# A change to a kernel

A Trainium2 kernel in Tile. Each change is traced through the code before it is run; then its result is given, and at the end why.

## The inputs

From the reference program:

~~~python
D_MODEL = 2048
BATCH = 1
SEQ = 256
DEPTH = 1
GRID_W = 64
PLE_DIM = 256
D_ATTN = D_MODEL // 2
D_CONV = D_MODEL - D_ATTN
N_HEADS = 8
HEAD_DIM = D_ATTN // N_HEADS
N_CONV_GROUPS = 8
CONV_W = 3
WIN_ROWS_MAX = 8
WIN_COLS = 16
D_FF = 5632
RMS_EPS = 1e-6
D_IN = 3 * D_ATTN + 3 * D_CONV
kernel_name = 'hybrid_natten_shortconv_macaron_block'
_first_inputs = setup_inputs
_narrow_inputs = setup_inputs
~~~

The reference program's inputs, by name, type and shape:

~~~text
x: float32 [1, 256, 2048]
p: float32 [1, 1, 256, 256]
ffn1_norm: float32 [1, 2048]
ffn1_wg: float32 [1, 2048, 5632]
ffn1_wu: float32 [1, 2048, 5632]
ffn1_wd: float32 [1, 5632, 2048]
mix_norm: float32 [1, 2048]
w_in: float32 [1, 2048, 6144]
rpb: float32 [1, 8, 15, 31]
conv_w: float32 [1, 3, 1024]
conv_b: float32 [1, 1024]
attn_out_norm: float32 [1, 1024]
conv_out_norm: float32 [1, 1024]
w_out: float32 [1, 2048, 2048]
ffn2_norm: float32 [1, 2048]
ffn2_wg: float32 [1, 2048, 5632]
ffn2_wu: float32 [1, 2048, 5632]
ffn2_wd: float32 [1, 5632, 2048]
ple_norm: float32 [1, 2048]
ple_w_gate: float32 [1, 2048, 2048]
ple_w_proj: float32 [1, 256, 2048]
final_norm: float32 [2048]
~~~

## The kernel

This version passes the check below.

~~~python
from collections import deque
from contextlib import ExitStack
from functools import partial
from itertools import chain
import concourse.bass as bass
import concourse.tile as tile
from concourse import mybir
from concourse.masks import make_identity
from concourse._compat import with_exitstack
F32 = mybir.dt.float32
F32R = mybir.dt.float32r
BF16 = mybir.dt.bfloat16
AF = mybir.ActivationFunctionType
ALU = mybir.AluOpType
AX = mybir.AxisListType
PSUM = bass.MemoryType.PSUM
P = 128
D = 2048
DFF = 5632
KT = D // P
NC = D // 512
SEQ = 256
EPS = 1e-6
SCALE = 128.0 ** -0.5
NWARM = 9
COL = dict(ffn1=0, mix=16, ffn2=32, ple=48, attn=64, conv=72, cb=80, cw=88)
NCOL = 112
@with_exitstack
def block_kernel(ctx, tc, x, xT, pT, cols, fin, bias, mask,
                 wg1, ws1, wu1, wd1, win, wout, wg2, ws2, wu2, wd2, wpg, wpp, out):
    nc = tc.nc
    cpool = ctx.enter_context(tc.tile_pool(name="const", bufs=1))
    wpool = ctx.enter_context(tc.tile_pool(name="weights", bufs=1))
    work = ctx.enter_context(tc.tile_pool(name="work", bufs=2))
    small = ctx.enter_context(tc.tile_pool(name="small", bufs=4))
    psum = ctx.enter_context(tc.tile_pool(name="psum", bufs=2, space=PSUM))
    def act(out, in_, func=AF.Copy, **kw):
        nc.scalar.activation(out=out, in_=in_, func=func, **kw)
    stt = nc.vector.scalar_tensor_tensor
    tt = nc.vector.tensor_tensor
    def f(ap):
        return ap.bitcast(F32)
    col = cpool.tile([P, NCOL], F32, name="col")
    nc.sync.dma_start(out=col, in_=cols)
    ident = cpool.tile([P, P], F32, name="ident")
    make_identity(nc, ident)
    warm = cpool.tile([P, 1], F32, name="warm")
    nc.gpsimd.memset(warm, 1.0)
    act(warm, warm, AF.Silu)
    warm2 = work.tile([P, 512], BF16, tag="junk", name="warm2", bufs=1)
    nc.vector.memset(warm2, 0.0)
    wps = psum.tile([P, 512], F32, tag="tr", name="warm_ps")
    for i in range(NWARM):
        nc.tensor.matmul(wps, lhsT=warm2[:, 0:P], rhs=warm2, start=i == 0, stop=i == NWARM - 1)
    mhalf = cpool.tile([P, 8], F32, name="mhalf")
    nc.gpsimd.memset(mhalf, -0.5)
    h = [cpool.tile([P, D], F32, name=f"h{t}") for t in range(2)]
    aTh = [cpool.tile([P, 4, SEQ], F32R, name=f"aTh{c}") for c in range(4)]
    aTl = [cpool.tile([P, 4, SEQ], F32R, name=f"aTl{c}") for c in range(4)]
    banks = dict(wide=True, unit=0, tr=0)
    def tr_ps(name):
        banks["tr"] += 1
        tag = "pb" if banks["wide"] and banks["tr"] % 2 else "tr"
        return psum.tile([P, 512], F32, tag=tag, name=name)
    def unit_ps(name, wide=True):
        banks["unit"] += 1
        tag = "pa" if wide and banks["unit"] % 2 else "mm"
        return [psum.tile([P, 512], F32, tag=tag, name=f"{name}_{t}") for t in range(2)]
    def big(j, name):
        return (work.tile([P, 4, SEQ], F32R, tag=f"gh{j}", name=name + "h", bufs=1),
                work.tile([P, 4, SEQ], F32R, tag=f"gl{j}", name=name + "l", bufs=1))
    def wk(name):
        return work.tile([P, 512], F32, tag="wk", name=name, bufs=WK)
    WK = 10
    HELD = 6
    def raw_tile(name):
        return wpool.tile([P, 1024], F32, tag="raw", name=f"raw_{name}", bufs=6)
    def fetch(src, name):
        raw = raw_tile(name)
        nc.sync.dma_start(out=raw, in_=src)
        return raw
    def split(raw, name, parts=1):
        hi = wpool.tile([P, 1024], F32R, tag="whi", name=f"whi_{name}", bufs=HELD)
        lo = wpool.tile([P, 1024], F32R, tag="wlo", name=f"wlo_{name}", bufs=HELD)
        n = 1024 // parts
        for i in range(parts):
            sl = slice(i * n, (i + 1) * n)
            act(hi[:, sl], raw[:, sl])
            tt(out=lo[:, sl], in0=raw[:, sl], in1=f(hi[:, sl]), op=ALU.subtract)
        return hi, lo
    def mm3(ps, xh, xl, wh, wl, first, last):
        nc.tensor.matmul(ps, lhsT=xh, rhs=wh, start=first, stop=False)
        nc.tensor.matmul(ps, lhsT=xh, rhs=wl, start=False, stop=False)
        nc.tensor.matmul(ps, lhsT=xl, rhs=wh, start=False, stop=last)
    queue = deque()
    def pump(n=1):
        for _ in range(min(n, len(queue))):
            queue.popleft()()
    def products(ps, x, k, w, kk, last):
        for j in range(2):
            for t in range(2):
                tsl = slice(t * P, (t + 1) * P)
                mm3(ps[t], x[0][:, k + j, tsl], x[1][:, k + j, tsl],
                    w[0][:, j * 512:(j + 1) * 512], w[1][:, j * 512:(j + 1) * 512],
                    kk + j == 0, kk + j == last)
    def unit(w, n, name, lhs, flush_at=None):
        ps = unit_ps(name)
        ng = len(lhs)
        for g in range(ng):
            if g == flush_at:
                pump(len(queue))
            for s in range(2):
                nm = f"{name}_{g}_{s}"
                wt = split(fetch(w[n, g][:, s * 1024:(s + 1) * 1024], nm), nm)
                products(ps, lhs[g], 2 * s, wt, g * 4 + 2 * s, ng * 4 - 1)
                pump()
        return ps
    def unit_items(w, n, name, lhs, done, wide=False, early=None, late=None):
        st = {}
        ng = len(lhs)
        def prep(g, s):
            nm = f"{name}_{g}_{s}"
            src = w[n, g][:, s * 1024:(s + 1) * 1024]
            if early is not None:
                out = early(g, s, nm, src)
            else:
                out = split(fetch(src, nm), nm)
            if late is not None:
                late(g, s)
            return out
        def run(g, s, wt):
            if "ps" not in st:
                banks["wide"] = wide
                st["ps"] = unit_ps(name, wide)
            products(st["ps"], lhs[g], 2 * s, wt, g * 4 + 2 * s, ng * 4 - 1)
            due = min(1, len(queue))
            if g == ng - 1 and s == 1:
                done(st["ps"])
            pump(due)
        for g in range(ng):
            for s in range(2):
                yield 1, partial(prep, g, s), partial(run, g, s)
    def drive(items):
        bb = nc.cur_bb.bb
        first = len(bb.instructions)
        held = 0
        todo = deque()
        def run_one():
            cost, data, run = todo.popleft()
            run(data)
            return cost
        for cost, prep, run in items:
            while held + cost > HELD:
                held -= run_one()
            todo.append((cost, prep() if prep is not None else None, run))
            held += cost
        while todo:
            run_one()
        prev = {}
        for ins in list(bb.instructions)[first:]:
            e = ins.engine
            if e in prev:
                tc.add_manual_dep(ins, prev[e], mybir.DependencyInfo(
                    mybir.DependencyClass.NoSync, mybir.DependencyReason.DATA),
                    reason="program order")
            prev[e] = ins.name
    aT = list(zip(aTh, aTl))
    def split_ps(ps, hi, lo):
        act(hi, ps)
        tt(out=lo, in0=ps, in1=f(hi), op=ALU.subtract)
    stats = {}
    nslot = {}
    def square_stat(which, i, t, o=None, n=512):
        if o is None:
            o = i * 512
        if (which, t) not in stats:
            stats[which, t] = small.tile([P, 5], F32, tag=f"ss{t}", name=f"ss_{which}_{t}", bufs=2)
            nslot[which, t] = 0
        nslot[which, t] += 1
        junk = work.tile([P, 512], F32, tag="junk", name=f"junk_{which}_{i}_{t}", bufs=1)
        act(junk[:, 0:n], h[t][:, o:o + n], AF.Square, accum_out=stats[which, t][:, i:i + 1])
    def rstd_of(which, only=None):
        nm = f"{which}_{only}"
        tsel = (0, 1) if only is None else (only,)
        n = len(tsel)
        s = small.tile([P, n], F32, tag="sm", name=f"sm_{nm}")
        for i, t in enumerate(tsel):
            nc.vector.tensor_reduce(out=s[:, i:i + 1], in_=stats[which, t][:, 0:nslot[which, t]],
                                    op=ALU.add, axis=AX.X)
        s2 = small.tile([P, n], F32, tag="sm2", name=f"sm2_{nm}")
        nc.vector.tensor_scalar(out=s2, in0=s, scalar1=1.0 / D, scalar2=EPS,
                                op0=ALU.mult, op1=ALU.add)
        r = small.tile([P, n], F32, tag="rstd", name=f"rstd_{nm}", bufs=4)
        nc.gpsimd.tensor_tensor(out=r, in0=s2, in1=mhalf[:, 0:n], op=ALU.pow)
        return r
    def next_aT(which, c, p):
        ps = tr_ps(f"trh_{which}_{c}_{p}")
        for kk in range(2):
            k = p * 2 + kk
            for t in range(2):
                nc.tensor.transpose(ps[:, kk * 256 + t * P:kk * 256 + (t + 1) * P],
                                    h[t][:, c * 512 + k * P:c * 512 + (k + 1) * P], ident)
        for kk in range(2):
            k = p * 2 + kk
            g = col[:, COL[which] + c * 4 + k:COL[which] + c * 4 + k + 1]
            act(aTh[c][:, k, :], ps[:, kk * 256:(kk + 1) * 256], scale=g)
            stt(out=aTl[c][:, k, :], in0=ps[:, kk * 256:(kk + 1) * 256], scalar=g,
                in1=f(aTh[c][:, k, :]), op0=ALU.mult, op1=ALU.subtract)
            if which == "ffn2":
                keep(c, k, ps[:, kk * 256:(kk + 1) * 256], g)
    def finish_chunk(which, c):
        for p in range(2):
            queue.append(partial(next_aT, which, c, p))
        if which == "ffn2" and c < 2:
            for p in range(2):
                queue.append(partial(factors, which, c, p))
        for t in range(2):
            square_stat(which, c, t)
    xraw = {}
    full = {}
    def keep(c, k, src, g):
        p = k // 2
        if (c, p) not in full:
            full[c, p] = wk(f"a{c}_{p}")
        act(full[c, p][:, (k % 2) * SEQ:(k % 2 + 1) * SEQ], src, scale=g)
    def load_xT(c, k0, n):
        if c not in xraw:
            xraw[c] = work.tile([P, 4, SEQ], F32, tag="y", name=f"xT_{c}", bufs=2)
        raw = xraw[c]
        nc.sync.dma_start(out=raw[:, k0:k0 + n, :],
                          in_=xT[c].rearrange("p (k s) -> p k s", k=4)[:, k0:k0 + n, :])
        for k in range(k0, k0 + n):
            g = col[:, c * 4 + k:c * 4 + k + 1]
            act(aTh[c][:, k, :], raw[:, k, :], scale=g)
            stt(out=aTl[c][:, k, :], in0=raw[:, k, :], scalar=g, in1=f(aTh[c][:, k, :]),
                op0=ALU.mult, op1=ALU.subtract)
            keep(c, k, raw[:, k, :], g)
    def load_x(g):
        if g in (1, 2):
            t = g - 1
            nc.sync.dma_start(out=h[t], in_=x[t * P:(t + 1) * P, :])
            for c in range(4):
                square_stat("ffn1", c, t)
    def transpose_pair(z, p, name):
        ps = tr_ps(f"{name}_{p}")
        for kk in range(2):
            for t in range(2):
                nc.tensor.transpose(ps[:, kk * 256 + t * P:kk * 256 + (t + 1) * P],
                                    z[t][:, (p * 2 + kk) * P:(p * 2 + kk + 1) * P], ident)
        return ps.rearrange("p (k s) -> p k s", k=2)
    def pair_major(z, p, name, dst):
        hi, lo = dst
        tp = transpose_pair(z, p, name)
        split_ps(tp, hi[:, 2 * p:2 * p + 2, :], lo[:, 2 * p:2 * p + 2, :])
    SF = []
    homes = dict(ffn1=("v", "g2", "g3", "y"), ffn2=("v", "y", "g2", "g3"))
    pairs = dict(v=("vh", "vl"), y=("y", "y"), g2=("gh2", "gl2"), g3=("gh3", "gl3"))
    def factors(nm, c, p):
        if c == 0 and p == 0:
            del SF[:]
        if p == 0:
            tags = pairs[homes[nm][c]]
            SF.append([work.tile([P, 4, 2, P], F32R, tag=tags[i], name=f"{nm}s{'hl'[i]}{c}",
                                 bufs=2 if tags[i] == "y" else 1) for i in range(2)])
        sh, sl = SF[c]
        a = full.pop((c, p))
        a11, a21, a12, a22 = [a[:, i * P:(i + 1) * P] for i in range(4)]
        v = wk(f"{nm}sv{c}_{p}").rearrange("p (i s) -> p i s", i=4)
        tt(out=v[:, 0], in0=a21, in1=a22, op=ALU.subtract)
        tt(out=v[:, 2], in0=a21, in1=a11, op=ALU.subtract)
        tt(out=v[:, 1], in0=a22, in1=v[:, 2], op=ALU.subtract)
        tt(out=v[:, 3], in0=a12, in1=v[:, 1], op=ALU.subtract)
        act(sh[:, :, p], v)
        tt(out=sl[:, :, p], in0=v, in1=f(sh[:, :, p]), op=ALU.subtract)
    def aux(i, k):
        c, j = k // 2, k % 2
        return SF[c][0][:, i - 1, j, :], SF[c][1][:, i - 1, j, :]
    def quad(r, o, k):
        c, j = k // 2, (k % 2) * 2 + o
        return aTh[c][:, j, r * P:(r + 1) * P], aTl[c][:, j, r * P:(r + 1) * P]
    class Pair:
        def __init__(self, nm, w, i, gate):
            self.nm, self.w, self.i, self.gate = f"{nm}s{i}", w, i, gate
        def mm(self, q, x, w, k):
            xh, xl = x
            mm3(self.q[q], xh, xl, w[0], w[1], k == 0, k == 7)
        def prep(self, n):
            nm = f"{self.nm}_{n}"
            w = self.w[self.i]
            if n < 8:
                r = [fetch(w[n, h_], f"{nm}_{h_}") for h_ in range(2)]
                b12, b21, b11, b22 = [r[h_][:, j * 512:(j + 1) * 512]
                                      for h_ in range(2) for j in range(2)]
                tt(out=b12, in0=b12, in1=b22, op=ALU.add)
                tt(out=b11, in0=b12, in1=b11, op=ALU.add)
                tt(out=b22, in0=b11, in1=b21, op=ALU.add)
                return [split(r[h_], f"{nm}_{h_}") for h_ in range(2)]
            k0 = 2 * (n - 8)
            t1 = raw_tile(f"{nm}_t")
            nc.sync.dma_start(out=t1.rearrange("p (k c) -> p k c", k=2),
                              in_=w[k0:k0 + 2, 0, :, 0:512].rearrange("k p c -> p k c"))
            rs = [fetch(w[k0, 1], f"{nm}_0"), fetch(w[k0 + 1, 1], f"{nm}_1")]
            for d in range(2):
                sl = slice(d * 512, (d + 1) * 512)
                tt(out=t1[:, sl], in0=t1[:, sl], in1=rs[d][:, 0:512], op=ALU.add)
            us = [split(rs[d], f"{nm}_{d}") for d in range(2)]
            return us + [split(t1, f"{nm}_t")]
        def run(self, n, us):
            if n in (0, 8):
                self.q = {q: psum.tile([P, 512], F32, tag=tag, name=f"{self.nm}q{q}")
                          for q, tag in (((7, "pa"), (2, "pa"), (6, "pb"), (4, "pb")) if n == 0
                                         else ((1, "pa"), (5, "pa"), (3, "pb")))}
            def col_of(u, j):
                return [z[:, j * 512:(j + 1) * 512] for z in u]
            if n < 8:
                for q, x, h_, j in ((7, aux(3, n), 0, 0), (2, quad(0, 1, n), 0, 1),
                                    (6, aux(2, n), 1, 0), (4, quad(1, 1, n), 1, 1)):
                    self.mm(q, x, col_of(us[h_], j), n)
                if n == 7:
                    self.half()
                return
            k0 = 2 * (n - 8)
            for d in range(2):
                self.mm(1, quad(0, 0, k0 + d), col_of(us[d], 0), k0 + d)
                self.mm(3, aux(4, k0 + d), col_of(us[d], 1), k0 + d)
            for d in range(2):
                self.mm(5, aux(1, k0 + d), col_of(us[2], d), k0 + d)
            if n == 11:
                self.whole()
        def items(self):
            for n in range(12):
                yield 2 if n < 8 else 3, partial(self.prep, n), partial(self.run, n)
        def half(self):
            q = self.q
            self.c = [wk(f"{self.nm}c{i}") for i in range(4)]
            c11, c12, c21, c22 = self.c
            act(c12, q[6])
            act(c11, q[2])
            tt(out=c22, in0=q[7], in1=c12, op=ALU.add)
            tt(out=c21, in0=q[4], in1=c22, op=ALU.subtract)
        def whole(self):
            q = self.q
            c11, c12, c21, c22 = self.c
            x = wk(f"{self.nm}x")
            act(x, q[1])
            tt(out=c11, in0=c11, in1=x, op=ALU.add)
            tt(out=c21, in0=c21, in1=x, op=ALU.add)
            tt(out=x, in0=q[5], in1=x, op=ALU.subtract)
            tt(out=c22, in0=c22, in1=x, op=ALU.add)
            tt(out=c12, in0=c12, in1=x, op=ALU.add)
            tt(out=c12, in0=q[3], in1=c12, op=ALU.add)
            def silu(t):
                for z in self.c[2 * t:2 * t + 2]:
                    act(z, z, AF.Silu, scale=self.gate["rstd"][:, t:t + 1])
            queue.extend([lambda: (silu(0), silu(1)), self.after]
                         + [lambda: None] * self.gap + [self.turn])
    def swiglu(nm, nxt, wg, ws, wu, wd, first):
        gate = {}
        g0 = [wk(f"{nm}sg0_{t}") for t in range(2)]
        def gate0(early=None, late=None):
            def done(ps):
                if first:
                    for t in range(2):
                        act(g0[t], ps[t])
                gate["pg"] = g0 if first else ps
                if not first:
                    silu0()
            return unit_items(wg, 0, f"{nm}g0", aT, done, wide=first, early=early, late=late)
        def silu0():
            if first:
                gate["rstd"] = rstd_of(nm)
            for t in range(2):
                act(g0[t], gate["pg"][t], AF.Silu, scale=gate["rstd"][:, t:t + 1])
        def turned(gs, fc, dst):
            dst.append(big(fc - 1 & 1, f"{nm}g{fc}"))
            def turn(d=dst[-1]):
                for p in range(2):
                    pair_major(gs, p, f"{nm}gT{fc}", d)
            return turn
        def gated(pu, gs):
            for t in range(2):
                stt(out=gs[t], in0=pu[t], scalar=gate["rstd"][:, t:t + 1], in1=gs[t],
                    op0=ALU.mult, op1=ALU.mult)
        def up0(sets, late=None):
            def done(pu):
                if first:
                    silu0()
                gated(pu, g0)
                queue.append(turned(g0, 0, sets))
            return unit_items(wu, 0, f"{nm}u0", aT, done, late=late)
        def up_a(fc, pr, sets, late=None):
            def done(pu):
                ua = [wk(f"{nm}ua{fc}_{t}") for t in range(2)]
                for t in range(2):
                    act(ua[t], pu[t], scale=gate["rstd"][:, t:t + 1])
                pr.ua = ua
            return unit_items(wu, fc, f"{nm}u{fc}", aT, done, late=late)
        def up_b(fc, pr, sets):
            def done(pu):
                if fc == 2:
                    ub = [wk(f"{nm}ub{fc}_{t}") for t in range(2)]
                    for t in range(2):
                        act(ub[t], pu[t], scale=gate["rstd"][:, t:t + 1])
                    pr.ub = ub
                    return
                gs = [pr.c[1], pr.c[3]]
                gated(pu, gs)
                queue.append(turned(gs, fc, sets))
            return unit_items(wu, fc, f"{nm}u{fc}", aT, done)
        def pair(i):
            pr = Pair(nm, ws, i, gate)
            pr.sets = []
            pr.gap = 0 if first and i == 0 else 1
            def after_b():
                for t in range(2):
                    tt(out=pr.c[2 * t + 1], in0=pr.ub[t], in1=pr.c[2 * t + 1], op=ALU.mult)
                queue.append(turned([pr.c[1], pr.c[3]], 2, pr.sets))
            def after():
                for t in range(2):
                    tt(out=pr.c[2 * t], in0=pr.ua[t], in1=pr.c[2 * t], op=ALU.mult)
                pr.turn_a = turned([pr.c[0], pr.c[2]], 1 + 2 * i, pr.sets)
                if i == 0:
                    queue.append(after_b)
            pr.after = after
            pr.turn = lambda: pr.turn_a()
            return pr
        def ups(i, pr):
            yield from up_a(1 + 2 * i, pr, pr.sets)
            yield from up_b(2 + 2 * i, pr, pr.sets)
        class Lazy:
            def __init__(self, sets, n):
                self.sets, self.n = sets, n
            def __len__(self):
                return self.n
            def __getitem__(self, i):
                return self.sets[i]
        def down(c0, n, sets, last, wide=False):
            for c in range(4):
                def done(po, c=c):
                    for t in range(2):
                        hs = h[t][:, c * 512:(c + 1) * 512]
                        stt(out=hs, in0=po[t], scalar=0.5, in1=hs, op0=ALU.mult, op1=ALU.add)
                    if last:
                        finish_chunk(nxt, c)
                yield from unit_items(wd[:, c0:c0 + n], c, f"{nm}d{c0}_{c}", Lazy(sets, n), done,
                                      wide=wide)
        def opening(pr):
            sets = []
            if first:
                def late(g, s):
                    if s == 0:
                        load_x(g)
                        factors(nm, g // 2, g % 2)
                def later(g, s):
                    if s == 0:
                        factors(nm, 2 + g // 2, g % 2)
                yield from up0(sets, late)
                yield from up_a(1, pr, pr.sets, later)
                yield from up_b(2, pr, pr.sets)
            else:
                yield from gate0()
                yield from up0(sets)
                yield from ups(0, pr)
            yield from down(0, 1, sets, False)
        def plain_stream(prs):
            yield from opening(prs[0])
            for i in range(5):
                yield from down(1 + 2 * i, 2, prs[i].sets, i == 4, i == 4)
                if i < 4:
                    yield from ups(i + 1, prs[i + 1])
        def early(g, s, nm_, src):
            raw = raw_tile(nm_)
            m = 1 if g == 0 else 2
            for i in range(0, 2, m):
                load_xT(g, 2 * s + i, m)
                isl = slice(i * 512, (i + m) * 512)
                nc.sync.dma_start(out=raw[:, isl], in_=src[:, isl])
            out = split(raw, nm_, 2)
            return out
        def everything():
            if first:
                yield from gate0(early)
                at = [8, 10, 12, 14, 16, 18, 20, 22, 24, 26, 28, 29]
                base = 32
            else:
                queue.append(lambda: gate.update(rstd=rstd_of(nm)))
                for c in (2, 3):
                    for p in range(2):
                        queue.append(partial(factors, nm, c, p))
                at = [8, 10, 13, 16, 18, 20, 22, 24, 26, 28, 30, 32]
                base = 40
            prs = [pair(i) for i in range(5)]
            places = list(at)
            for i in range(4):
                places += [base + 32 * i + o for o in (0, 2, 4, 6, 8, 10, 12, 14, 16, 20, 24, 26)]
            u = plain_stream(prs)
            n = 0
            steps = chain.from_iterable(pr.items() for pr in prs)
            for place in places:
                while n < place:
                    yield next(u)
                    n += 1
                yield next(steps)
            yield from u
        drive(everything())
        banks["wide"] = True
    swiglu("ffn1", "mix", wg1, ws1, wu1, wd1, True)
    rstd = rstd_of("mix")
    def evict_scaled(ps, name):
        z = []
        for t in range(2):
            zt = wk(f"{name}_{t}")
            act(zt, ps[t], scale=rstd[:, t:t + 1])
            z.append(zt)
        return z
    def group_norm(y, gcol, j, slot, name):
        yn = [None, None]
        def normalise(t):
            ps = tr_ps(f"yt_{name}_{t}")
            ss = small.tile([P, 4], F32, tag="gs", name=f"gs_{name}_{t}")
            for g in range(4):
                gsl = slice(g * P, (g + 1) * P)
                nc.tensor.transpose(ps[:, gsl], y[:, g, t * P:(t + 1) * P], ident)
            junk = work.tile([P, 512], F32, tag="junk", name=f"gj_{name}_{t}", bufs=1)
            for g in range(4):
                gsl = slice(g * P, (g + 1) * P)
                act(junk[:, gsl], ps[:, gsl], AF.Square, accum_out=ss[:, g:g + 1])
            s2 = small.tile([P, 4], F32, tag="gs2", name=f"gs2_{name}_{t}")
            nc.vector.tensor_scalar(out=s2, in0=ss, scalar1=1.0 / 128, scalar2=EPS,
                                    op0=ALU.mult, op1=ALU.add)
            r = small.tile([P, 4], F32, tag="gr", name=f"gr_{name}_{t}")
            nc.gpsimd.tensor_tensor(out=r, in0=s2, in1=mhalf[:, 0:4], op=ALU.pow)
            yn[t] = wk(f"yn_{name}_{t}")
            tt(out=yn[t].rearrange("p (g c) -> p g c", g=4),
               in0=ps.rearrange("p (g c) -> p g c", g=4),
               in1=r.unsqueeze(2).broadcast_to([P, 4, P]), op=ALU.mult)
        def gained(p):
            if p == 0:
                mixed[slot] = big(j, f"m_{name}")
            mh, ml = mixed[slot]
            tp = transpose_pair(yn, p, f"yn_{name}")
            for i in range(2):
                k = p * 2 + i
                g = col[:, gcol + k:gcol + k + 1]
                act(mh[:, k, :], tp[:, i, :], scale=g)
                stt(out=ml[:, k, :], in0=tp[:, i, :], scalar=g, in1=f(mh[:, k, :]),
                    op0=ALU.mult, op1=ALU.subtract)
        def both():
            normalise(0)
            normalise(1)
        return [both, lambda: None, partial(gained, 0), partial(gained, 1)]
    msk = cpool.tile([P, 64], F32, name="msk")
    nc.sync.dma_start(out=msk, in_=mask)
    mixed = [None] * 4
    def head_major(z, j, name, dst):
        def step(p):
            if p == 0:
                dst.append(big(j, name))
            pair_major(z, p, f"{name}T", dst[0])
        queue.append(partial(step, 0))
        queue.append(partial(step, 1))
    def attention(c):
        qd, kd = [], []
        head_major(evict_scaled(unit(win, c, f"q{c}", aT), f"q{c}"), 2, f"q{c}", qd)
        head_major(evict_scaled(unit(win, 2 + c, f"k{c}", aT), f"k{c}"), 3, f"k{c}", kd)
        prob = {}
        ots = {}
        phl = {}
        y = work.tile([P, 4, SEQ], F32, tag="y", name=f"ya{c}", bufs=2)
        def scores(pr, t):
            nm = f"{c}_{pr}_{t}"
            (qh, ql), (kh, kl) = qd[0], kd[0]
            bm = work.tile([P, 512], F32, tag="bm", name=f"bm_{nm}", bufs=2)
            nc.sync.dma_start(out=bm, in_=bias[t, c * 2 + pr])
            nc.gpsimd.tensor_tensor(out=bm.rearrange("p (a b) -> p a b", b=64),
                                    in0=bm.rearrange("p (a b) -> p a b", b=64),
                                    in1=msk.unsqueeze(1).broadcast_to([P, 8, 64]),
                                    op=ALU.add)
            ps = tr_ps(f"s_{nm}")
            for i in range(2):
                hd = pr * 2 + i
                tsl = slice(t * P, (t + 1) * P)
                mm3(ps[:, i * 256:(i + 1) * 256], qh[:, hd, tsl], ql[:, hd, tsl],
                    kh[:, hd, :], kl[:, hd, :], True, True)
            s = wk(f"sc_{nm}")
            stt(out=s, in0=ps, scalar=SCALE, in1=bm, op0=ALU.mult, op1=ALU.add)
            mx = small.tile([P, 2], F32, tag="mx", name=f"mx_{nm}")
            nc.vector.tensor_reduce(out=mx, in_=s.rearrange("p (a b) -> p a b", a=2),
                                    op=ALU.max, axis=AX.X, negate=True)
            z = small.tile([P, 2], F32, tag="z", name=f"z_{nm}")
            for i in range(2):
                act(s[:, i * 256:(i + 1) * 256], s[:, i * 256:(i + 1) * 256], AF.Exp,
                    bias=mx[:, i:i + 1], accum_out=z[:, i:i + 1])
            rz = small.tile([P, 2], F32, tag="rz", name=f"rz_{nm}")
            nc.vector.reciprocal(out=rz, in_=z)
            for i in range(2):
                nc.vector.tensor_scalar_mul(s[:, i * 256:(i + 1) * 256],
                                            s[:, i * 256:(i + 1) * 256], rz[:, i:i + 1])
            prob[pr, t] = s
        def probT(hd):
            pr, i = hd // 2, hd % 2
            ps = tr_ps(f"pT_{c}_{hd}")
            for kt in range(2):
                for t in range(2):
                    nc.tensor.transpose(ps[:, kt * 256 + t * P:kt * 256 + (t + 1) * P],
                                        prob[pr, t][:, i * 256 + kt * P:i * 256 + (kt + 1) * P],
                                        ident)
            ph = work.tile([P, 512], F32R, tag="ph", name=f"ph_{c}_{hd}", bufs=2)
            pl = work.tile([P, 512], F32R, tag="pl", name=f"pl_{c}_{hd}", bufs=2)
            split_ps(ps, ph, pl)
            phl[hd] = ph, pl
        def attend(hd):
            pr, i = hd // 2, hd % 2
            if i == 0:
                ots[pr] = tr_ps(f"ot_{c}_{pr}")
            ot = ots[pr]
            ph, pl = phl[hd]
            for kt in range(2):
                ksl = slice(kt * 256, (kt + 1) * 256)
                hsl = slice(hd * P, (hd + 1) * P)
                mm3(ot[:, i * 256:(i + 1) * 256], vh[:, kt, hsl], vl[:, kt, hsl],
                    ph[:, ksl], pl[:, ksl], kt == 0, kt == 1)
            if i == 1:
                act(y[:, 2 * pr:2 * pr + 2, :], ot.rearrange("p (k s) -> p k s", k=2))
        queue.extend(partial(scores, pr, t) for pr in range(2) for t in range(2))
        pv = unit(win, 4 + c, f"v{c}", aT)
        vh = work.tile([P, 2, 512], F32R, tag="vh", name=f"vh{c}", bufs=1)
        vl = work.tile([P, 2, 512], F32R, tag="vl", name=f"vl{c}", bufs=1)
        for t in range(2):
            act(vh[:, t, :], pv[t], scale=rstd[:, t:t + 1])
            stt(out=vl[:, t, :], in0=pv[t], scalar=rstd[:, t:t + 1], in1=f(vh[:, t, :]),
                op0=ALU.mult, op1=ALU.subtract)
        queue.append(partial(probT, 0))
        for hd in range(3):
            queue.append(partial(probT, hd + 1))
            queue.append(partial(attend, hd))
        queue.append(partial(attend, 3))
        queue.extend(group_norm(y, COL["attn"] + c * 4, c, c, f"a{c}"))
    def conv(c):
        zc = evict_scaled(unit(win, 8 + c, f"c{c}", aT), f"c{c}")
        pu = unit(win, 10 + c, f"u{c}", aT)
        for t in range(2):
            stt(out=zc[t], in0=pu[t], scalar=rstd[:, t:t + 1], in1=zc[t],
                op0=ALU.mult, op1=ALU.mult)
        y = work.tile([P, 4, SEQ], F32, tag="y", name=f"yc{c}", bufs=2)
        def w(j, g):
            o = COL["cw"] + j * 8 + c * 4 + g
            return col[:, o:o + 1]
        def taps(p):
            tp = transpose_pair(zc, p, f"cu{c}")
            for i in range(2):
                g = p * 2 + i
                act(y[:, g, :], tp[:, i, :], AF.Identity, scale=w(1, g),
                    bias=col[:, COL["cb"] + c * 4 + g:COL["cb"] + c * 4 + g + 1])
                stt(out=y[:, g, 1:], in0=tp[:, i, 0:SEQ - 1], scalar=w(0, g), in1=y[:, g, 1:],
                    op0=ALU.mult, op1=ALU.add)
                stt(out=y[:, g, 0:SEQ - 1], in0=tp[:, i, 1:], scalar=w(2, g),
                    in1=y[:, g, 0:SEQ - 1], op0=ALU.mult, op1=ALU.add)
        def gate(p):
            tp = transpose_pair(zb, p, f"zb{c}")
            tt(out=y[:, 2 * p:2 * p + 2, :], in0=tp, in1=y[:, 2 * p:2 * p + 2, :], op=ALU.mult)
        queue.extend(partial(taps, p) for p in range(2))
        zb = evict_scaled(unit(win, 6 + c, f"b{c}", aT), f"b{c}")
        queue.append(lambda: (gate(0), gate(1)))
        queue.extend(group_norm(y, COL["conv"] + c * 4, 2 + c, 2 + c, f"c{c}"))
    attention(0)
    attention(1)
    conv(0)
    conv(1)
    for c in range(4):
        po = unit(wout, c, f"o{c}", mixed, flush_at=3 if c == 0 else 4)
        for t in range(2):
            hs = h[t][:, c * 512:(c + 1) * 512]
            tt(out=hs, in0=po[t], in1=hs, op=ALU.add)
        finish_chunk("ffn2", c)
    swiglu("ffn2", "ple", wg2, ws2, wu2, wd2, False)
    rstd = rstd_of("ple")
    praw = wk("praw").rearrange("p (k s) -> p k s", k=2)
    nc.sync.dma_start(out=praw, in_=pT.rearrange("p (k s) -> p k s", k=2))
    pTh = work.tile([P, 512], F32R, tag="ph", name="pTh", bufs=2).rearrange("p (k s) -> p k s", k=2)
    pTl = work.tile([P, 512], F32R, tag="pl", name="pTl", bufs=2).rearrange("p (k s) -> p k s", k=2)
    act(pTh, praw)
    tt(out=pTl, in0=praw, in1=f(pTh), op=ALU.subtract)
    gfin = [work.tile([P, 1024], F32, tag=f"gl{i}", name=f"gfin{i}", bufs=1) for i in range(2)]
    for i in range(2):
        nc.sync.dma_start(out=gfin[i], in_=fin[i].broadcast_to([P, 1024]))
    hgt = [work.tile([P, 1024], F32, tag=f"gh{i}", name=f"hg{i}", bufs=1) for i in range(4)]
    hg = [[hgt[t * 2 + c // 2][:, (c % 2) * 512:(c % 2 + 1) * 512] for c in range(4)]
          for t in range(2)]
    def ple_sig(t, i, n, pgate):
        s = wk(f"sig{i}_{t}")[:, 0:n]
        act(s, pgate, AF.Sigmoid, scale=rstd[:, t:t + 1])
        return s
    def ple_add(t, i, o, n, s, proj):
        tt(out=s, in0=s, in1=proj, op=ALU.mult)
        hs = h[t][:, o:o + n]
        tt(out=hs, in0=hs, in1=s, op=ALU.add)
        square_stat("fin", i, t, o, n)
    for c in range(4):
        hi, lo = split(fetch(wpp[c // 2][:, (c % 2) * 1024:(c % 2 + 1) * 1024], f"ppr{c}"), f"pp{c}")
        pp = [tr_ps(f"pp{c}_{t}") for t in range(2)]
        for j in range(2):
            for t in range(2):
                tsl = slice(t * P, (t + 1) * P)
                mm3(pp[t], pTh[:, j, tsl], pTl[:, j, tsl], hi[:, j * 512:(j + 1) * 512],
                    lo[:, j * 512:(j + 1) * 512], j == 0, j == 1)
        pr = []
        for t in range(2):
            w_ = wk(f"prj{c}_{t}")
            act(w_, pp[t])
            pr.append(w_)
        if c < 3:
            pg = unit(wpg, c, f"pg{c}", aT)
            for t in range(2):
                ple_add(t, c, c * 512, 512, ple_sig(t, c, 512, pg[t]), pr[t])
                nc.gpsimd.tensor_tensor(out=hg[t][c], in0=h[t][:, c * 512:(c + 1) * 512],
                                        in1=gfin[c // 2][:, (c % 2) * 512:(c % 2 + 1) * 512],
                                        op=ALU.mult)
    pg = unit_ps("pg3")
    pgb = tr_ps("pg3_b")
    late = []
    for g in range(4):
        xh, xl = aT[g]
        for s in range(2):
            hi, lo = split(fetch(wpg[3, g][:, s * 1024:(s + 1) * 1024], f"pg3r_{g}_{s}"),
                           f"pg3_{g}_{s}")
            for j in range(2):
                k = s * 2 + j
                ops = (xh[:, k], xl[:, k], hi[:, j * 512:(j + 1) * 512],
                       lo[:, j * 512:(j + 1) * 512], g * 4 + k)
                late.append(ops)
        if g == 1:
            for t in range(2):
                for a, b, c_, d, kk in late:
                    tsl = slice(t * P, (t + 1) * P)
                    if t == 0:
                        mm3(pg[0], a[:, tsl], b[:, tsl], c_, d, kk == 0, False)
                    else:
                        mm3(pg[1][:, 0:256], a[:, tsl], b[:, tsl], c_[:, 0:256], d[:, 0:256],
                            kk == 0, False)
                        mm3(pgb[:, 0:256], a[:, tsl], b[:, tsl], c_[:, 256:], d[:, 256:],
                            kk == 0, False)
            late = []
    for a, b, c_, d, kk in late:
        mm3(pg[0], a[:, 0:P], b[:, 0:P], c_, d, False, kk == 15)
    for o, dst in ((0, pg[1]), (256, pgb)):
        for a, b, c_, d, kk in late:
            mm3(dst[:, 0:256], a[:, P:], b[:, P:], c_[:, o:o + 256], d[:, o:o + 256],
                False, kk == 15)
    def finish(t):
        r = rstd_of("fin", t)
        for c in range(3):
            if c == 1:
                nc.vector.tensor_scalar_mul(hg[t][c], hg[t][c], r)
            else:
                act(hg[t][c], hg[t][c], scale=r)
            nc.sync.dma_start(out=out[t * P:(t + 1) * P, c * 512:(c + 1) * 512], in_=hg[t][c])
        stt(out=hg[t][3], in0=h[t][:, 1536:], scalar=r, in1=gfin[1][:, 512:],
            op0=ALU.mult, op1=ALU.mult)
        nc.sync.dma_start(out=out[t * P:(t + 1) * P, 1536:], in_=hg[t][3])
    ple_add(0, 3, 1536, 512, ple_sig(0, 3, 512, pg[0]), pr[0])
    sa = ple_sig(1, 3, 256, pg[1][:, 0:256])
    sb = ple_sig(1, 4, 256, pgb[:, 0:256])
    ple_add(1, 3, 1536, 256, sa, pr[1][:, 0:256])
    ple_add(1, 4, 1792, 256, sb, pr[1][:, 256:])
    finish(0)
    finish(1)
def kernel(x, p, ffn1_norm, ffn1_wg, ffn1_wu, ffn1_wd, mix_norm, w_in, rpb, conv_w, conv_b,
           attn_out_norm, conv_out_norm, w_out, ffn2_norm, ffn2_wg, ffn2_wu, ffn2_wd,
           ple_norm, ple_w_gate, ple_w_proj, final_norm):
    import numpy as np
    import concourse.bacc as bacc
    from concourse.bass_utils import run_bass_kernel_spmd
    def tiles(w):
        w = np.asarray(w)[0]
        k, n = w.shape
        return np.ascontiguousarray(
            w.reshape(k // 512, 4, P, n // 512, 512).transpose(3, 0, 2, 1, 4)
        ).reshape(n // 512, k // 512, P, 2048)
    def quads(w):
        w = np.asarray(w)[0][:, 512:]
        return np.ascontiguousarray(
            w.reshape(8, 2, P, 5, 2, 512)[:, (0, 1, 0, 1), :, :, (1, 0, 0, 1)]
            .reshape(2, 2, 8, P, 5, 512).transpose(4, 2, 0, 3, 1, 5)).reshape(5, 8, 2, P, 1024)
    def kmajor(a):
        a = np.asarray(a)
        c = a.shape[1] // 512
        return np.ascontiguousarray(
            a.T.reshape(c, 4, P, SEQ).transpose(0, 2, 1, 3)).reshape(c, P, 4 * SEQ)
    def colv(v):
        return np.asarray(v).reshape(-1, P).T
    x2 = np.asarray(x)[0]
    p2 = np.asarray(p)[0, 0]
    cols = np.ascontiguousarray(np.concatenate(
        [colv(ffn1_norm[0]), colv(mix_norm[0]), colv(ffn2_norm[0]), colv(ple_norm[0]),
         colv(attn_out_norm[0]), colv(conv_out_norm[0]), colv(conv_b[0]),
         colv(conv_w[0][0]), colv(conv_w[0][1]), colv(conv_w[0][2])], axis=1))
    s = np.arange(SEQ)
    row, cc = s // 64, s % 64
    rr = row[None, :] - row[:, None] + 7
    rc = np.clip(cc[None, :] - cc[:, None], -15, 15) + 15
    tab = np.asarray(rpb)[0][:, rr, rc]
    tab = np.ascontiguousarray(
        tab.reshape(4, 2, 2, P, SEQ).transpose(2, 0, 3, 1, 4)).reshape(2, 4, P, 512)
    c64 = np.arange(64)
    st = np.clip(c64 - 8, 0, 48)
    inwin = (c64[None, :] >= st[:, None]) & (c64[None, :] < st[:, None] + 16)
    msk = np.where(inwin, np.float32(0.0), np.float32(-1e30)).astype(np.float32)
    msk = np.ascontiguousarray(np.concatenate([msk, msk], axis=0))
    pw = np.ascontiguousarray(
        np.asarray(ple_w_proj)[0].reshape(2, P, 2, 2, 512).transpose(2, 1, 3, 0, 4)
    ).reshape(2, P, 2048)
    arrays = {
        "x": np.ascontiguousarray(x2),
        "xT": kmajor(x2),
        "pT": np.ascontiguousarray(p2.T.reshape(2, P, SEQ).transpose(1, 0, 2)).reshape(P, 512),
        "cols": cols,
        "fin": np.ascontiguousarray(np.asarray(final_norm).reshape(2, 1, 1024)),
        "bias": tab,
        "mask": msk,
        "wg1": tiles(ffn1_wg[:, :, :512]), "ws1": quads(ffn1_wg), "wu1": tiles(ffn1_wu), "wd1": tiles(ffn1_wd),
        "win": tiles(w_in), "wout": tiles(w_out),
        "wg2": tiles(ffn2_wg[:, :, :512]), "ws2": quads(ffn2_wg), "wu2": tiles(ffn2_wu), "wd2": tiles(ffn2_wd),
        "wpg": tiles(ple_w_gate), "wpp": pw,
    }
    nc = bacc.Bacc("TRN2", target_bir_lowering=False, num_devices=1)
    args = [nc.dram_tensor(f"in_{n}", a.shape, mybir.dt.from_np(a.dtype),
                           kind="ExternalInput").ap() for n, a in arrays.items()]
    args.append(nc.dram_tensor("out_0", (SEQ, D), F32, kind="ExternalOutput").ap())
    with tile.TileContext(nc) as tc:
        block_kernel(tc, *args)
    r = run_bass_kernel_spmd(nc, [{f"in_{n}": a for n, a in arrays.items()}], core_ids=[0])
    return r.results[0]["out_0"].reshape(1, SEQ, D)
~~~

## The check

Each version is built for the chip and then run in the instruction-level simulator with its race detector on. The run must end, and the outputs must be finite and agree with the reference within bounds. A version can fail by a data race, a semaphore race, a deadlock, NaN or inf, wrong values, a read of memory that it has not written, or a refusal by the build. The simulator fills memory that was never written with NaN and refuses most reads of bytes that still belong to an earlier tile. Tile gives a tile its slot at its first write; tiles of one tag take their slots in the order in which the code first writes them, while other ready work may be reordered; a deadlock over slots is found when the kernel is built.

## Change 1, to the kernel above

~~~diff
--- before.py
+++ after.py
@@ -27,7 +27,7 @@
 NCOL = 112
 @with_exitstack
 def block_kernel(ctx, tc, x, xT, pT, cols, fin, bias, mask,
-                 wg1, ws1, wu1, wd1, win, wout, wg2, ws2, wu2, wd2, wpg, wpp, out):
+                 wg1, ws1, wu1, wv1, wd1, win, wout, wg2, ws2, wu2, wv2, wd2, wpg, wpp, out):
     nc = tc.nc
     cpool = ctx.enter_context(tc.tile_pool(name="const", bufs=1))
     wpool = ctx.enter_context(tc.tile_pool(name="weights", bufs=1))
@@ -71,7 +71,7 @@
                 work.tile([P, 4, SEQ], F32R, tag=f"gl{j}", name=name + "l", bufs=1))
     def wk(name):
         return work.tile([P, 512], F32, tag="wk", name=name, bufs=WK)
-    WK = 10
+    WK = 11
     HELD = 6
     def raw_tile(name):
         return wpool.tile([P, 1024], F32, tag="raw", name=f"raw_{name}", bufs=6)
@@ -281,6 +281,8 @@
     class Pair:
         def __init__(self, nm, w, i, gate):
             self.nm, self.w, self.i, self.gate = f"{nm}s{i}", w, i, gate
+            self.silu = True
+            self.needs = {"gate", "up"}
         def mm(self, q, x, w, k):
             xh, xl = x
             mm3(self.q[q], xh, xl, w[0], w[1], k == 0, k == 7)
@@ -352,9 +354,14 @@
             def silu(t):
                 for z in self.c[2 * t:2 * t + 2]:
                     act(z, z, AF.Silu, scale=self.gate["rstd"][:, t:t + 1])
-            queue.extend([lambda: (silu(0), silu(1)), self.after]
-                         + [lambda: None] * self.gap + [self.turn])
-    def swiglu(nm, nxt, wg, ws, wu, wd, first):
+            if self.silu:
+                queue.append(lambda: (silu(0), silu(1)))
+            self.needs.discard("gate")
+            self.go()
+        def go(self):
+            if not self.needs and self.after is not None:
+                queue.extend([self.after] + [lambda: None] * self.gap + [self.turn])
+    def swiglu(nm, nxt, wg, ws, wu, wv, wd, first):
         gate = {}
         g0 = [wk(f"{nm}sg0_{t}") for t in range(2)]
         def gate0(early=None, late=None):
@@ -394,6 +401,8 @@
                 for t in range(2):
                     act(ua[t], pu[t], scale=gate["rstd"][:, t:t + 1])
                 pr.ua = ua
+                pr.needs.discard("up")
+                pr.go()
             return unit_items(wu, fc, f"{nm}u{fc}", aT, done, late=late)
         def up_b(fc, pr, sets):
             def done(pu):
@@ -467,7 +476,8 @@
             for i in range(5):
                 yield from down(1 + 2 * i, 2, prs[i].sets, i == 4, i == 4)
                 if i < 4:
-                    yield from ups(i + 1, prs[i + 1])
+                    if i < 3:
+                        yield from ups(i + 1, prs[i + 1])
         def early(g, s, nm_, src):
             raw = raw_tile(nm_)
             m = 1 if g == 0 else 2
@@ -490,12 +500,34 @@
                 at = [8, 10, 13, 16, 18, 20, 22, 24, 26, 28, 30, 32]
                 base = 40
             prs = [pair(i) for i in range(5)]
+            prs[4].after = None
+            ue = Pair(f"{nm}v", wv, 0, gate)
+            ue.silu = False
+            ue.needs = {"gate"}
+            ue.gap = 1
+            def both():
+                for i in range(4):
+                    stt(out=prs[4].c[i], in0=ue.c[i], scalar=gate["rstd"][:, i // 2:i // 2 + 1],
+                        in1=prs[4].c[i], op0=ALU.mult, op1=ALU.mult)
+                ue.turns = [turned([prs[4].c[j], prs[4].c[2 + j]], 9 + j, prs[4].sets)
+                            for j in range(2)]
+                queue.append(lambda: ue.turns[1]())
+            ue.after = both
+            ue.turn = lambda: ue.turns[0]()
             places = list(at)
-            for i in range(4):
-                places += [base + 32 * i + o for o in (0, 2, 4, 6, 8, 10, 12, 14, 16, 20, 24, 26)]
+            edges = {32 * i + o for i in range(4) for o in (0, 4, 8, 12, 16, 24) if 32 * i + o < 112}
+            credit = 0.0
+            left = 60
+            for n in range(107):
+                credit += 61 / 107
+                if left and (credit >= 1 or n in edges and credit > 0.3 or n == 0):
+                    places.append(base + n)
+                    credit -= 1
+                    left -= 1
+            assert not left, left
             u = plain_stream(prs)
             n = 0
-            steps = chain.from_iterable(pr.items() for pr in prs)
+            steps = chain.from_iterable(pr.items() for pr in prs + [ue])
             for place in places:
                 while n < place:
                     yield next(u)
@@ -504,7 +536,7 @@
             yield from u
         drive(everything())
         banks["wide"] = True
-    swiglu("ffn1", "mix", wg1, ws1, wu1, wd1, True)
+    swiglu("ffn1", "mix", wg1, ws1, wu1, wv1, wd1, True)
     rstd = rstd_of("mix")
     def evict_scaled(ps, name):
         z = []
@@ -673,7 +705,7 @@
             hs = h[t][:, c * 512:(c + 1) * 512]
             tt(out=hs, in0=po[t], in1=hs, op=ALU.add)
         finish_chunk("ffn2", c)
-    swiglu("ffn2", "ple", wg2, ws2, wu2, wd2, False)
+    swiglu("ffn2", "ple", wg2, ws2, wu2, wv2, wd2, False)
     rstd = rstd_of("ple")
     praw = wk("praw").rearrange("p (k s) -> p k s", k=2)
     nc.sync.dma_start(out=praw, in_=pT.rearrange("p (k s) -> p k s", k=2))
@@ -777,11 +809,12 @@
         return np.ascontiguousarray(
             w.reshape(k // 512, 4, P, n // 512, 512).transpose(3, 0, 2, 1, 4)
         ).reshape(n // 512, k // 512, P, 2048)
-    def quads(w):
-        w = np.asarray(w)[0][:, 512:]
+    def quads(w, o=512):
+        w = np.asarray(w)[0][:, o:]
+        m = w.shape[1] // 1024
         return np.ascontiguousarray(
-            w.reshape(8, 2, P, 5, 2, 512)[:, (0, 1, 0, 1), :, :, (1, 0, 0, 1)]
-            .reshape(2, 2, 8, P, 5, 512).transpose(4, 2, 0, 3, 1, 5)).reshape(5, 8, 2, P, 1024)
+            w.reshape(8, 2, P, m, 2, 512)[:, (0, 1, 0, 1), :, :, (1, 0, 0, 1)]
+            .reshape(2, 2, 8, P, m, 512).transpose(4, 2, 0, 3, 1, 5)).reshape(m, 8, 2, P, 1024)
     def kmajor(a):
         a = np.asarray(a)
         c = a.shape[1] // 512
@@ -818,9 +851,9 @@
         "fin": np.ascontiguousarray(np.asarray(final_norm).reshape(2, 1, 1024)),
         "bias": tab,
         "mask": msk,
-        "wg1": tiles(ffn1_wg[:, :, :512]), "ws1": quads(ffn1_wg), "wu1": tiles(ffn1_wu), "wd1": tiles(ffn1_wd),
+        "wg1": tiles(ffn1_wg[:, :, :512]), "ws1": quads(ffn1_wg), "wu1": tiles(ffn1_wu[:, :, :4608]), "wv1": quads(ffn1_wu, 4608), "wd1": tiles(ffn1_wd),
         "win": tiles(w_in), "wout": tiles(w_out),
-        "wg2": tiles(ffn2_wg[:, :, :512]), "ws2": quads(ffn2_wg), "wu2": tiles(ffn2_wu), "wd2": tiles(ffn2_wd),
+        "wg2": tiles(ffn2_wg[:, :, :512]), "ws2": quads(ffn2_wg), "wu2": tiles(ffn2_wu[:, :, :4608]), "wv2": quads(ffn2_wu, 4608), "wd2": tiles(ffn2_wd),
         "wpg": tiles(ple_w_gate), "wpp": pw,
     }
     nc = bacc.Bacc("TRN2", target_bir_lowering=False, num_devices=1)
~~~

### Trace

**1. Hunks in order.**
- The signature gains `wv1`, `wv2`.
- `WK` goes from 10 to 11, one more 2048-byte slot of tag `wk`.
- `Pair` gains `silu`, `needs` and `go`. `whole` queues the silu, drops "gate" and calls `go`.
- `up_a`'s `done` drops "up" and calls `go`.
- `plain_stream` no longer yields `ups(4, ...)`.
- `everything` adds `ue`, a Pair over `wv`, with `both` and two turns into `prs[4].sets`, plus a computed `places` list.
- Both `swiglu` calls pass `wv`.
- `quads` takes an offset; `wu*` shrinks to 4608 columns and `wv*` is added.

**2. Host shapes.** 4608/512 = 9 blocks. `up0` and `ups(0..3)` use fc 0 to 8, so every index is in range. `quads(w, 4608)` leaves 1024 columns, so m = 1 and the shape is (1, 8, 2, 128, 1024), which `wv` with i = 0 indexes. For the gate, m = 5 as before. The arguments follow the dict's order: `wu1, wv1, wd1`. Closed.

**3. SBUF space, in bytes per partition.**
- Const: 448 + 512 + 32 + 32 + 16384 (h) + 16384 + 16384 (aT) + 256 = 50432.
- Weights: 18 × 4096 = 73728.
- Work: junk 2048, gh/gl 32768, wk 22528, y 8192, vh/vl 8192, bm 4096, ph/pl 8192 = 86016.
- Small: about 40 slots of 32 = 1280.

The total is 211456. The Trainium skill puts usable SBUF at about 208 KiB, or 212992. It fits, with about 1.5 KiB left.

**4. Is the number of places right?** There are 72 steps (6 Pairs of 12) and 12 entries in `at`, so 60 more are needed. After each n the credit is 61(n+1)/107 minus the places made. By hand the places fall at n = 0, 3, 4, 7, 8, 10, 12, 14, 15, 16, 19, 21 (pair 1); 22 to 42 (pair 2); 43 to 63 (pair 3); 64 to 84 (pair 4); and 85, 87, 88, 91, 92, 94, 96, 98, 99, 100, 103, 104 (`ue`). The 60th is n = 104, so `assert not left` holds.

**5. The stream after `base`.** Each `down(…, 2, …)` has 4 × 2 × 2 = 16 items and each `ups` has 16. With offsets from `base`: down(1) 0–15, ups(1) 16–31, down(3) 32–47, ups(2) 48–63, down(5) 64–79, ups(3) 80–95, down(7) 96–111, down(9) 112–127. A step at place n runs before item n.

**6. Do the pairs' factors exist when used?**
- Pair 1: `whole` at 21, silu pumped at 21, `up_a` done at 23, then `after` at 24 and turn at 26. `up_b` is done at 31 and its turn is at 32, before item 34 needs `sets[1]`.
- Pair 3: `whole` at 63, silu at 63. `up_a` is done at 87, `after` at 88, turn at 90, the fc 8 turn at 96, before item 98.
- Pair 4: silu at 84; `after` is None, so `go` queues nothing.

The `sets` order is right in each. Closed.

**7. `wk` slots.** At 76 the c tiles of pairs 3 and 4 make 8. Pair 3's `ua` at 87 makes 10. Pair 3's c tiles are released by the turns at 90 and 96, before `ue`'s four at 98. `x` never makes more than 11. No cycle appears in this tag.

**8. `ue`'s turns.** `whole` runs before item 104 and queues `both`, one empty entry and `turn`. The queue is otherwise empty: its last entry ran at 96. `pump(due)` takes one per item, so `both` runs at 104, the empty entry at 105, turn 0 at 106, and turn 1, which `both` appended, at 107. All this precedes down(9) at 112, so `prs[4].sets` has data in time by program order.

**9. Which slots do those turns write?** `dst.append(big(fc - 1 & 1, ...))` gives fc 9 → 0 and fc 10 → 1: tags `gh0/gl0` and `gh1/gl1`, each with `bufs=1`. The holders then are pair 3's fc 7 → 0 and fc 8 → 1. down(7) reads those for every c: c = 2 is items 104–107, c = 3 is 108–111. Hence `gh0` has readers at 108–109 and `gh1` at 110–111, all traced after turn 0. In the earlier code `ups(4)` stood between down(7) and the next turns.

**10. Can those readers go ahead of turn 0's write?** Turn 0 calls `split_ps`: `act(hi, ps)` is the first write of the new `gh0` tile and must await the old tile's release, thus the matmuls of items 108–109. `drive` chains every instruction to its engine's previous one ("program order"), so ScalarE stops at this `act`, and VectorE stops at `tt(out=lo, in0=ps, in1=f(hi), ...)`, which reads `hi`.

Weights are not the obstacle: six held preps mean items 107–111 were split before run 106. The PSUM tiles are. Item 107 ends c = 2, and its `done` reads `po` with `stt` on VectorE, behind the stopped `tt`. Item 108 calls `unit_ps(name, False)`: two tiles of tag `mm`, which has two slots, both held by c = 2's `po`. So item 108 awaits item 107's `stt`, the `stt` awaits turn 0's `tt`, the `tt` awaits the `act`, and the `act` awaits items 108–109. That is a closed cycle.

**11. A second closure.** With `banks["wide"]` False, `tr_ps` gives only tag `tr`, two slots. Turn 0's p = 0 and p = 1 fill both and their readers are stopped. Turn 1's transposes at 107 need a third, and they precede item 108 on TensorE. TensorE thus stops even before item 108.

**12. Could another schedule escape?** The manual dependencies fix each engine's order, and `gh0` has only one slot. `wide=True` comes only with item 112. In ffn1 `base` is 32 and in ffn2 40, but the offsets are equal, so ffn1 meets it first.

**13. The remaining arithmetic.** `both` uses `stt` with SBUF operands and `rstd` columns i // 2: c11 and c12 take t = 0, c21 and c22 take t = 1. The j pairing (c11, c21) and (c12, c22) matches fc 9 and 10. No fault there.

**14. Weighing.** The values, shapes and space hold. The cycle of steps 9–11 is certain on any order that keeps `drive`'s chains, and slot deadlocks are found while building, before any value is computed. The forecast is a deadlock over `gh0/gl0` in the first `swiglu`.

Verdict before the run: it deadlocks (chance of passing: 4 in 100).

### Result

The version deadlocked.

~~~text
DeadlockException: Deadlock detected!
Tile bm_0_1_0_6579 (needed by I-6580, InstDMACopy from kernel.py::606) is waiting for a slot of tag 'bm' of pool 'work' (bufs=2); all of that tag's slots are held by bm_0_0_0_6501, bm_0_0_1_6540.
Tile ffn1g9h_5575 (needed by I-5620, InstActivation from kernel.py::38) is waiting for a slot of tag 'gh0' of pool 'work' (bufs=1); all of that tag's slots are held by ffn1g7h_4936.
Tile ffn1gT10_0_5649 (needed by I-5650, InstMatmult from kernel.py::248) is waiting for a slot of tag 'tr' of pool 'psum' (bufs=2); all of that tag's slots are held by ffn1gT9_0_5615, ffn1gT9_1_5622.
Tile raw_ffn1d9_1_1_0_5759 (needed by I-5760, InstDMACopy from kernel.py::80) is waiting for a slot of tag 'raw' of pool 'weights' (bufs=6); all of that tag's slots are held by raw_ffn1d9_0_0_0_5629, raw_ffn1d9_0_0_1_5663, raw_ffn1d9_0_1_0_5683, raw_ffn1d9_0_1_1_5701, raw_ffn1d9_1_0_0_5719, raw_ffn1d9_1_0_1_5739.
If the tiles on a line above must be live at the same time, raise bufs= for their tag or give some of them another tag.
  line 863, in kernel: with tile.TileContext(nc) as tc:
~~~

## Trying a fix

Steps 8 to 11 found it: ffn1g9h_5575 waits in I-5620 for gh0, held by ffn1g7h_4936 through items 108 and 109; gT10_0_5649 in I-5650 waits for tr, held by both gT9 tiles. `ue.gap = 1` must delay turn 0 beyond 109 and turn 1 beyond 111's products.

~~~diff
--- before.py
+++ after.py
@@ -505,5 +505,5 @@
             ue.silu = False
             ue.needs = {"gate"}
-            ue.gap = 1
+            ue.gap = 5
             def both():
                 for i in range(4):
~~~

`both` stays at 104, five empty entries fill 105 to 109, and the turns come at 110 and 111, after the last reads of gh0 and gh1 and before down(9) reads at 112 and 114. No tile is added; `wk` stays within 11 and SBUF at 211456 bytes. The risks left are an unseen fault after this one, in placement or in the rounding of the new up product, which now goes through sums and differences. Passing is likely. Chance of passing: 88 in 100.

The patched version passed the check.

The pass is in keeping with the new turn places and the `wk` count, which it does not print, and bears out that the tiles fit and that the values of `both` are right; the patched version was not run on a chip. It cures the fault for the check, with `ue` kept. "Must delay turn 0 beyond 109 and turn 1 beyond 111's products" is too strong in both parts. With turn 0 at 108 and turn 1 at 109 or 110 the code shows no cycle, since the c = 3 PSUM tiles are taken at 108 and items 109 to 111 need no further tile.

## Why change 1 failed

The rule that decides comes from the code: `bufs=1` makes a new `gh0` tile wait for the last read of the old one, and `add_manual_dep` in `drive` keeps each engine's order, so those reads may not need anything freed behind the new write. The messages show the slot waits; the chaining is read from `drive`. Before the change 14 items of `ups(4)`, 112 to 125, ran between down(7) and the fc 9 turn, and all 16 before the fc 10 turn at 128.

On a chip. The build stops while the instructions are being ordered, so no program exists and nothing reaches a chip.

The trace in hindsight. The forecast was right. Steps 9 to 11 decided it; step 11 names the `tr` wait that the message prints. Recounted and sound: 60 places ending at 104, 211456 bytes, turns at 106 and 107, readers at 108–111.

Step 12 is false in "`wide=True` comes only with item 112": in ffn1 `gate0` also passes `wide=first`, which is True, before `up0` sets it False. It holds for the items after 106, so the conclusion stands. The last sentence of step 9 is inexact: in the earlier code the fc 9 turn came at 125, inside `ups(4)`, though still after the last reads of `gh0`.

Step 10's `mm` wait is sound as a dependence but is not printed, because TensorE stops at the transposes of turn 1 first, as step 11 says. The first result settles that the cycle is met in ffn1. The patched version ran to its end in the check, which bears out steps 7 and 13 on the `wk` slots and the values in `both`.

To carry over. When a change removes work that stood between the last reader of a single-slot tile and the next write to its tag, place both on the item count: under chained engine order, a write traced before those reads deadlocks when something the reads need, here a PSUM tile, is freed only by work behind that write.
